# A change to a kernel

A Trainium2 kernel in raw Bass. Each change is traced through the code before it is run; then its result is given, and at the end why.

## The inputs

From the reference program:

~~~python
D_MODEL = 1024
BATCH = 1
SEQ = 256
DEPTH = 2
DN_HEADS = 8
DN_DK = 128
DN_DV = 128
DN_CONV = 4
DN_CHUNK = 64
SB_HEADS = 8
SB_DH = 64
SB_BLOCK = 128
D_FF = 3584
N_EXPERTS = 8
TOP_K = 2
MOE_BLOCK = 128
EPS = 1e-6
N_DENSE = (DEPTH + 1) // 2
N_MOE = DEPTH // 2
N_BRANCH = 2
DN_QK = DN_HEADS * DN_DK
DN_V = DN_HEADS * DN_DV
SB_W = SB_HEADS * SB_DH
_WIDTHS = (2 * DN_QK + DN_V, DN_V, DN_HEADS, DN_HEADS, SB_W, SB_W, SB_W, N_BRANCH * D_MODEL)
IN_COLS = sum(_WIDTHS)
SPLIT_AT = tuple(int(s) for s in np.cumsum(_WIDTHS)[:-1])
DEPTH_2 = 1
N_MEM = 256
SSD_D_INNER = D_MODEL
SSD_HEAD_DIM = 64
SSD_HEADS = SSD_D_INNER // SSD_HEAD_DIM
SSD_GROUPS = 4
SSD_HEADS_PER_GROUP = SSD_HEADS // SSD_GROUPS
SSD_STATE = 128
SSD_CONV = 4
SSD_CHUNK = 128
SSD_CONV_DIM = SSD_D_INNER + 2 * SSD_GROUPS * SSD_STATE
DIL_PAIRS = ((128, 1), (512, 4), (2048, 16))
DIL_HEADS_PER_GROUP = 4
DIL_HEAD_DIM = 64
DIL_HEADS = len(DIL_PAIRS) * DIL_HEADS_PER_GROUP
MEM_HEADS = 4
OFF_Z = 0
def setup_inputs(seed=0):
    out = dict(first_inputs(seed))
    for name, value in second_inputs(seed + 1).items():
        if name != "x":
            out[name + "_2"] = value
    return out
def setup_inputs(seed=0):
    import zlib
    import numpy as np
    out = dict(_drawn_inputs(seed))
    spreads = {}
    factors = {'dn_out_norm': 2.702,
     'router_b': 3.534,
     'dil_q_norm_w_2': 5.625,
     'dil_k_norm_w_2': 4.982,
     'mem_norm_w_2': 5.187,
     'mem_q_norm_w_2': 7.384,
     'mem_k_norm_w_2': 6.007,
     'ssd_conv_b_2': 8.0,
     'ssd_d_2': 8.0,
     'ssd_norm_w_2': 5.355,
     'norm_ffn_w_2': 3.814}
    for name, (base, spread) in spreads.items():
        noise = np.random.default_rng([zlib.crc32(name.encode()), seed]).standard_normal(out[name].shape)
        drawn = base * np.exp(spread * noise) if base else spread * noise
        out[name] = __import__('jax').numpy.asarray(drawn.astype(out[name].dtype))
    for name, factor in factors.items():
        out[name] = (out[name] * factor).astype(out[name].dtype)
    return out
~~~

## The kernel

This version passes the check below. Parts that the changes do not touch are left out, as marked.

~~~python
from contextlib import ExitStack
import numpy as np
import concourse.bass as bass
from concourse import mybir
F32 = mybir.dt.float32
U32 = mybir.dt.uint32
I32 = mybir.dt.int32
F32R = mybir.dt.float32r
ALU = mybir.AluOpType
ACT = mybir.ActivationFunctionType
AX = mybir.AxisListType
P = 128
T = 256
TT = T // P
D = 1024
KC = D // P
EPS = 1e-6
NEG = -1.0e30
R = 3
# ... lines 20 to 25 left out
NE = 8
# ... lines 27 to 44 left out
NK = 128
# ... lines 46 to 105 left out
class Kern:
# ... lines 107 to 117 left out
        self.ps = ctx.enter_context(nc.psum_tensor("psum_all", [P, 8, 512], F32))
# ... lines 119 to 132 left out
    def issue(self, sp, upto):
        upto = min(upto, len(self.value))
        for name, g0, n, loads, each in self.groups:
            lo, hi = max(self.issued, g0), min(upto, g0 + n)
# ... lines 137 to 174 left out
    def signals(self, n):
        return [next(self.sems) for _ in range(n)]
# ... lines 177 to 193 left out
def half(ps, b):
    return ps[:, b // 2, (b % 2) * T:(b % 2) * T + T]
# ... lines 196 to 204 left out
        self.squared, self.summed, self.mean, self.root, self.inverse, self.normed, self.ready, self.made, self.split = signals
# ... lines 206 to 242 left out
def project(k, name, src, norm, parts, h, dest, ahead=R, conv=None, extra=None):
    H = 2
    HALF = SLOT // 2
    with ExitStack() as ctx:
# ... lines 247 to 253 left out
        with k.stage(name) as st:
            block = st.block
            nm.begin(st.signals(9), half(k.ps, 12))
            high_made, low_made, copied, scaled, step, convolved, done = st.signals(7)
# ... lines 258 to 278 left out
            def _(pe):
                nm.sums(pe)
                for i, (g, blk) in enumerate(panels):
                    if i >= R:
                        pe.wait_ge(copied, i - R + 1)
                    hi = high[:, i % H].rearrange("p (c n) -> p c n", c=KC)
                    lo = k.low[:, g % R].rearrange("p (c n) -> p c n", c=KC)
# ... lines 286 to 373 left out
def place_rows(ps, rows, p0=0):
# ... lines 375 to 386 left out
def prologue(k):
    a = k.a
    with ExitStack() as ctx:
# ... lines 390 to 392 left out
        with k.stage("prologue") as st:
            block = st.block
            in_tables, in_rows, in_x, rows_zero, turned, moved, exp_a = st.signals(7)
# ... lines 396 to 465 left out
class ModulationSums:
# ... lines 467 to 492 left out
    def units(self, dve, s):
        if s + 1 >= len(self.upto):
            return
        for u in range(self.upto[s], self.upto[s + 1]):
            dve.wait_ge(self.arrived[u % self.n_buf], 16 * (u // self.n_buf + 1))
            for e in range(2):
                self.chunk(dve, u // 4, 2 * (u % 4) + e, self.buf[:, u % self.n_buf, e])
# ... lines 500 to 550 left out
def rms(k, name, src, out, scale, shift=None, upto=0):
    with ExitStack() as ctx:
        sq = k.sb(f"sq_{name}", [P, KC, T], ctx=ctx)
        rs = k.sb(f"rs_{name}", [P, T], ctx=ctx)
        with k.stage(name) as st:
            block = st.block
            squared, summed, mean, root, chain, done = st.signals(6)
# ... lines 558 to 629 left out
def delta_heads(k, l, gcol, grow, bcol, brow):
    n, ia, w, rows = DNH, 2 * l, k.wba[:, l], 16
    x = k.proj[:, Q0:Q0 + 16]
    with ExitStack() as ctx:
# ... lines 634 to 640 left out
        with k.stage(f"delta_heads{l}") as st:
            block = st.block
            projected, biased, act_chain, logged, dve_chain, sums, turned, turned_out, spread, moved, has_beta, cleared = st.signals(12)
            squared, summed, mean, root, inverse, unit_spread, unit = st.signals(7)
# ... lines 645 to 735 left out
def delta_rule(k, l):
    H = DNH
    SYS = [(c, hh) for c in range(TT) for hh in (0, 4)]
    with ExitStack() as ctx:
# ... lines 740 to 754 left out
        with k.stage(f"delta_products{l}") as st:
            block = st.block
            turned, taken, multiplied, spread, decayed, chain, facs, facs_e, in_level, ends, parted = st.signals(11)
# ... lines 758 to 819 left out
        with k.stage(f"delta_inverse{l}") as st:
            block = st.block
            masked, right, copied, both, updated = st.signals(5)
# ... lines 823 to 953 left out
    with ExitStack() as ctx:
        sq = k.sb(f"sq_out{l}", [P, 8, T], ctx=ctx)
        rs = k.sb(f"rs_out{l}", [P, T], ctx=ctx)
        with k.stage(f"delta_norm{l}") as st:
            block = st.block
            squared, summed, mean, root, inverse, spreaded, weighed, done = st.signals(8)
# ... lines 960 to 994 left out
def to_tokens(k, name, blk0, n, out):
    with k.stage(name) as st:
        turned, moved = st.signals(2)
# ... lines 998 to 1012 left out
class StickBreaking:
    W = T + P
    H = SBH
# ... lines 1016 to 1115 left out
def branches(k, name, parts, gates, wout, gate, ahead=R, H=2):
# ... lines 1117 to 1121 left out
    with ExitStack() as ctx:
# ... lines 1123 to 1134 left out
        with k.stage(name) as st:
            block = st.block
            opened, made, taken, chain, source_made, source_split, high_made, low_made, merged_made, merged_split = st.signals(10)
# ... lines 1138 to 1316 left out
class DenseSwiglu:
# ... lines 1318 to 1323 left out
    def bound(self, pe, first):
        for b in range(4):
            mm = pe.matmul(self.k.ps[:, 4 + b, :], self.zero[:, 0:P], self.zero[:], start=first, stop=not first,
                           skip_group_check=True)
        return mm
    def products(self, pe, it):
# ... lines 1330 to 1343 left out
        for j in range(4):
            pe.wait_ge(self.hidden, it * 4 + (j + 2))
            for d in range(KC):
                mm = pe.matmul(self.acc[d], w2[:, j, d * P:(d + 1) * P], self.hid[:, j], start=False, stop=False,
                               skip_group_check=True)
# ... lines 1349 to 1377 left out
def ffn(k, norm, gate):
    F = FF // 512
    HALF = SLOT // 2
    with ExitStack() as ctx:
# ... lines 1382 to 1390 left out
        with k.stage("ffn") as st:
# ... lines 1392 to 1394 left out
            zeroed, high_made, low_made, silued, gated, hid_made, hid_split, out_done, added = st.signals(9)
# ... lines 1396 to 1423 left out
            def _(pe):
# ... lines 1425 to 1432 left out
                def up(u):
                    for h in range(2):
                        if u > 0:
                            pe.wait_ge(gated, 2 * (u - 1) + h + 1)
                        for q in range(2):
                            pe.wait_ge(low_made, count(q, h, u))
                            hi, lo = (t[:, q, h].rearrange("p (c n) -> p c n", c=KC) for t in (high, low))
# ... lines 1440 to 1447 left out
                def down(u):
                    for h in range(2):
                        pe.wait_ge(low_made, count(2, h, u))
                        pe.wait_ge(hid_split, 2 * u + h + 1)
                        hi, lo = (t[:, 2, h].rearrange("p (b n) -> p b n", b=2) for t in (high, low))
                        for j in range(2):
                            for d in range(KC):
                                for w, x in ((hi, hid_high), (hi, hid_low), (lo, hid_high)):
                                    mm = pe.matmul(acc[d], w[:, j, d * P:(d + 1) * P], x[:, u % 2, 2 * h + j], start=False, stop=False,
                                                   skip_group_check=True)
# ... lines 1458 to 1544 left out
def moe(k, gate, weight, gathered, scatter, largest):
    F = FF // 512
    rounds = NE * F
    with ExitStack() as ctx:
# ... lines 1549 to 1555 left out
        with k.stage("moe") as st:
            block = st.block
            zeroed, out_done, added, w1_used, w3_used, down_used, *dense = st.signals(10)
            silued, hidden, turned, turned_high, copied, out_moved, tokens_high, tokens_in = st.signals(8)
            high_made, low_made = st.signals(R), st.signals(R)
# ... lines 1561 to 1613 left out
            def _(pe):
# ... lines 1615 to 1620 left out
                with pe.If(tokens <= P):
                    def up(e, f):
# ... lines 1623 to 1625 left out
                        for q in range(2):
                            pe.wait_ge((silued, hidden)[q], it + 1)
                            hi = high[:, q].rearrange("p (c n) -> p c n", c=KC)
                            lo = k.low[:, q].rearrange("p (c n) -> p c n", c=KC)
                            for c in range(KC):
                                if c % 4 == 0:
                                    pe.wait_ge(low_made[q], it * 2 + (c // 4 + 1))
# ... lines 1633 to 1637 left out
                    def turn(e, f):
                        it = e * F + f
                        pe.wait_ge(hidden, it + 2)
                        pe.wait_ge(copied, it + 1)
# ... lines 1642 to 1644 left out
                    def down(e, f):
                        it = e * F + f
                        pe.wait_ge(copied, it + 2)
                        if f == 0:
                            pe.wait_ge(out_moved, e + 1)
                        hi = high[:, 2].rearrange("p (b n) -> p b n", b=4)
                        lo = k.low[:, 2].rearrange("p (b n) -> p b n", b=4)
                        for j in range(4):
                            if j % 2 == 0:
                                pe.wait_ge(low_made[2], it * 2 + (j // 2 + 1))
# ... lines 1655 to 1675 left out
            def _(act):
# ... lines 1677 to 1679 left out
                with act.If(tokens <= P):
                    act.sem_inc(silued, 1)
                    act.sem_inc(out_moved, 1)
                    def split(q, it):
                        for h in range(2):
                            act.wait_ge(k.moe_in[q][h], it * 16 + (16 * F + 16))
                            act.activation(high[:, q, h * HALF:(h + 1) * HALF], k.ring[:, q, h * HALF:(h + 1) * HALF],
                                           ACT.Copy).then_inc(high_made[q], 1)
# ... lines 1688 to 1718 left out
            def _(dve):
                tokens = dve.value_load(largest[0:1, 0:1], min_val=0, max_val=T)
                dve.sem_inc(down_used, 4)
                with dve.If(tokens > P):
                    dve.sem_inc(mlp.hidden, 1)
                    over(dve, lambda e, it: mlp.gates(dve, e, it))
                with dve.If(tokens <= P):
                    dve.sem_inc(hidden, 1)
                    dve.sem_inc(turned, 1)
                    dve.sem_inc(copied, 1)
                    def split(q, it):
                        for h in range(2):
                            part = slice(h * HALF, (h + 1) * HALF)
                            dve.wait_ge(high_made[q], it * 2 + (h + 1))
                            dve.tensor_tensor(k.low[:, q, part], k.ring[:, q, part], high[:, q, part].bitcast(F32),
                                              ALU.subtract).then_inc(low_made[q], 1)
# ... lines 1735 to 1739 left out
                    def turned_part(it):
                        dve.wait_ge(turned_high, it + 1)
                        dve.tensor_tensor(turned_l[:], k.ps[:, 2, :].rearrange("p (j t) -> p j t", j=4), turned_h[:].bitcast(F32),
                                          ALU.subtract).then_inc(copied, 1)
# ... lines 1744 to 1760 left out
def router(k, weight, gathered, scatter, largest):
    with ExitStack() as ctx:
# ... lines 1763 to 1769 left out
        chosen = k.sb("token_chosen", [P, TT, NE], ctx=ctx)
# ... lines 1771 to 1776 left out
        with k.stage("router") as st:
            block = st.block
            scored, chain, apart, exped, weighed, turned, turned_out, spread, moved = st.signals(9)
# ... lines 1780 to 1806 left out
            def _(dve):
# ... lines 1808 to 1814 left out
                dve.tensor_tensor(pr[:, :, 1], top[:, :, 1], top[:, :, 0], ALU.subtract).then_inc(apart, 1)
                dve.wait_ge(exped, 1)
# ... lines 1817 to 1822 left out
                dve.tensor_tensor(wt[:], wt[:], w2[:], ALU.add).then_inc(weighed, 1)
# ... lines 1824 to 1828 left out
            def _(act):
                act.wait_ge(apart, 1)
                act.activation(pr[:, :, 1], pr[:, :, 1], ACT.Exp).then_inc(exped, 1)
# ... lines 1832 to 1834 left out
                act.activation(weight[:], place_rows(k.ps, P)[:, 8:16], ACT.Copy).then_inc(moved, 1)
        with k.stage("dispatch") as st:
            block = st.block
            ranked, chain, selected, rows_turned, rows_moved, weights_turned, bank_free, filled, moved = st.signals(9)
# ... lines 1839 to 1842 left out
            def _(pe):
# ... lines 1844 to 1847 left out
                pe.matmul(k.ps[:, 0, 2 * NE:3 * NE], k.ones, chosen[:, 1], start=False, stop=True).then_inc(ranked, 1)
# ... lines 1849 to 1858 left out
                for c in range(KC):
# ... lines 1860 to 1862 left out
                    if c > 1:
                        pe.wait_ge(moved, c - 1)
# ... lines 1865 to 1871 left out
            def _(dve):
                link = Chain(dve, chain)
                dve.wait_ge(ranked, 1)
# ... lines 1875 to 1883 left out
            def _(act):
# ... lines 1885 to 1889 left out
                for c in range(KC):
                    b = 6 if c % 2 == 0 else 2
                    act.wait_ge(filled, c + 1)
                    act.activation(gathered[:, :, c * P:(c + 1) * P], k.ps[:, b:b + 2, :].rearrange("p b (e s) -> p (b e) s", e=4), ACT.Copy).then_inc(moved, 1)
def memory_keys(k, mk, mv):
    with ExitStack() as ctx:
        mt = k.sb("memT", [P, KC, T], ctx=ctx)
        with ExitStack() as c2:
            rows = k.sb("mem_rows", [P, TT, D], ctx=c2)
            with k.stage("memory_load") as st:
                block = st.block
                in_mem, turned, moved = st.signals(3)
# ... lines 1902 to 1915 left out
                def _(act):
                    act.wait_ge(turned, 1)
                    act.activation(mt[:], place_rows(k.ps, P)[:, 0:KC], ACT.Copy).then_inc(moved, 1)
# ... lines 1919 to 1921 left out
        with k.stage("memory_k_move") as st:
            moved, = st.signals(1)
# ... lines 1924 to 1927 left out
            def _(act):
                act.activation(mk[:], k.proj[:, 0:6], ACT.Copy).then_inc(moved, 1)
        to_tokens(k, "memory_turn", 6, 6, mv)
def memory_unit(k, name, b0, w):
# ... lines 1932 to 1939 left out
    with ExitStack() as ctx:
# ... lines 1941 to 1943 left out
        with k.stage(name) as st:
            block = st.block
            squared, summed, mean, root, inverse, spreaded, done, paired = st.signals(8)
# ... lines 1947 to 1957 left out
            def _(pe):
# ... lines 1959 to 1961 left out
                mm.then_inc(summed, 1)
                pe.wait_ge(paired, 1)
                pe.wait_ge(inverse, 1)
                for b in range(6):
                    pe.matmul(half(k.ps, 8 + b), spread(b), rs[0:MH], start=True, stop=True).then_inc(spreaded, 1)
            @block.vector
            def _(dve):
                dve.wait_ge(summed, 1)
                dve.tensor_scalar(rs[0:MH], k.ps[0:MH, 0, 0:T], 1.0 / MD, EPS, ALU.mult, ALU.add).then_inc(mean, 1)
                dve.wait_ge(root, 1)
                dve.reciprocal(rs[0:MH], rs[0:MH]).then_inc(inverse, 1)
                for b in range(6):
# ... lines 1974 to 1976 left out
                    dve.scalar_tensor_tensor(x, x, k.col(w, b % 3, 1), half(k.ps, 8 + b), ALU.mult, ALU.mult).then_inc(done, 1)
def ssd(k):
    W = T + P
    with ExitStack() as ctx:
# ... lines 1981 to 1986 left out
        with k.stage("ssd_products") as st:
            block = st.block
            turned, multiplied, moved = st.signals(3)
# ... lines 1990 to 2003 left out
            def _(dve):
                dve.wait_ge(turned, 1)
                for i in range(TT):
                    src = place_rows(k.ps, P)[:, 0:8, i * P:(i + 1) * P].rearrange("p b (h e) -> p b h e", h=2)
                    dt = dtcol[:, i].rearrange("p (b h) -> p b h", b=8).unsqueeze(3).to_broadcast([P, 8, 2, 64])
                    dve.tensor_tensor(xdt[:, i].rearrange("p (b h e) -> p b h e", b=8, h=2), src, dt, ALU.mult).then_inc(moved, 1)
            @block.scalar
            def _(act):
                act.wait_ge(multiplied, 1)
                act.activation(cb[:], k.ps[:, 4:8, 0:W], ACT.Copy).then_inc(moved, 1)
        dec = k.sb("ssd_decay", [P, 4, W], ctx=ctx)
        with k.stage("ssd_heads") as st:
            block = st.block
            spread, placed, exped, chain, weights, out_ready, out_taken, opened = st.signals(8)
            H = SSH
# ... lines 2019 to 2022 left out
            def _(pe):
# ... lines 2024 to 2027 left out
                def mix(h):
# ... lines 2029 to 2034 left out
                    pe.matmul(o[:, P:T], xdt[:, 1, 64 * h:64 * h + 64], dec[:, h % 4, T:W], start=False, stop=True, skip_group_check=True).then_inc(out_ready, 1)
# ... lines 2036 to 2041 left out
            def _(dve):
                def place(h):
# ... lines 2044 to 2048 left out
                    dve.scalar_tensor_tensor(d[:, 0:P], r[:, 0:P], a0, k.neg_le, ALU.subtract, ALU.add).then_inc(placed, 1)
                    dve.tensor_scalar(d[:, P:T], r[:, P:T], a0, None, ALU.subtract).then_inc(placed, 1)
                    dve.scalar_tensor_tensor(d[:, T:W], r[:, P:T], a1, k.neg_le, ALU.subtract, ALU.add).then_inc(placed, 1)
                def times(h):
                    dve.wait_ge(exped, h + 1)
                    dve.tensor_tensor(dec[:, h % 4], dec[:, h % 4], cb[:, h // 4], ALU.mult).then_inc(weights, 1)
                def take(b):
                    dve.wait_ge(out_ready, 2 * b + 2)
                    dve.scalar_tensor_tensor(k.o[:, b], k.proj[:, XS0 + b], k.col("ssd_d", b, 1), k.ps[:, 4 + b % 2, 0:T],
                                             ALU.mult, ALU.add).then_inc(out_taken, 1)
# ... lines 2059 to 2066 left out
            def _(act):
                for h in range(H):
                    act.wait_ge(placed, 3 * h + 3)
                    act.activation(dec[:, h % 4], dec[:, h % 4], ACT.Exp).then_inc(exped, 1)
# ... lines 2071 to 2079 left out
def second_norms(k, masks, parts):
# ... lines 2081 to 2090 left out
    with ExitStack() as ctx:
# ... lines 2092 to 2102 left out
        with k.stage("second_norms") as st:
            block = st.block
            in_pos, in_masks, pos_f, positions, chain, angled, sined = st.signals(7)
# ... lines 2106 to 2136 left out
            def _(pe):
# ... lines 2138 to 2168 left out
                for b in range(4):
                    spread_mem(b, half(k.ps, (14, 15, 0, 1)[b])).then_inc(mem_spread, 1)
# ... lines 2171 to 2173 left out
                for b in range(4, 6):
                    spread_mem(b, half(k.ps, 2 + b - 4)).then_inc(mem_spread, 1)
                for g in range(SSG):
                    pe.matmul(half(k.ps, 4 + g), k.ident[:, SSD + g:SSD + g + 1].to_broadcast([P, P]), rs[:], start=True, stop=True).then_inc(ssd_spread, 1)
            @block.vector
            def _(dve):
# ... lines 2180 to 2187 left out
                link(dve.tensor_scalar(turn[:], turn[:], ROUND, None, ALU.add))
                link(dve.tensor_scalar(turn[:], turn[:], ROUND, None, ALU.subtract))
                for c in (PI_1, PI_2, PI_3):
                    link(dve.scalar_tensor_tensor(ang[:], turn[:], -c, ang[:], ALU.mult, ALU.add))
                dve.wait_ge(cleared, 1)
                for r0, n, bank, summed, count in ((DIL, 24, 0, dil_summed, 64), (SSD, SSG, 1, ssd_summed, 2 * P), (MEM, MH, 2, mem_summed, MD)):
                    dve.wait_ge(summed, 1)
                    dve.tensor_scalar(rs[r0:r0 + n], k.ps[r0:r0 + n, bank, 0:T], 1.0 / count, EPS, ALU.mult, ALU.add).then_inc(mean, 1)
                link(dve.tensor_scalar(sn[:], ang[:], PI_MAX, -PI_MAX, ALU.min, ALU.max))
                link(dve.tensor_scalar(cs[:], ang[:], float(np.pi / 2), None, ALU.add))
# ... lines 2198 to 2214 left out
                for b in range(4):
                    dve.wait_ge(mem_spread, b // 2 * 2 + 2)
                    unit_mem(b, half(k.ps, (14, 15, 0, 1)[b]))
                dve.wait_ge(sined, 2)
                for m in range(2):
# ... lines 2220 to 2224 left out
                    link(dve.tensor_tensor(y, y, tmp[:], ALU.add))
                for b in range(4, 6):
                    dve.wait_ge(mem_spread, 6)
                    unit_mem(b, half(k.ps, 2 + b - 4))
                dve.wait_ge(gated, 2)
                for b in range(8):
                    if b % 4 == 0:
                        dve.wait_ge(ssd_spread, b // 2 + 2)
                    dve.scalar_tensor_tensor(o[:, b], o[:, b], k.col("ssd_norm_2", b, 1), half(k.ps, 4 + b // 2), ALU.mult, ALU.mult).then_inc(ssd_done, 1)
class SoftmaxItems:
# ... lines 2235 to 2243 left out
    def begin(self, signals):
        (self.scored, self.taken, self.maxed, self.exped, self.chain, self.normed, self.turned, self.moved, self.mixed) = signals
        self.n_chain = 0
    def link(self, dve, ins):
        ins.then_inc(self.chain, 1)
        self.n_chain += 1
        dve.wait_ge(self.chain, self.n_chain)
# ... lines 2251 to 2254 left out
    def turn(self, pe, n):
        pe.wait_ge(self.normed, n + 1)
        if n:
            pe.wait_ge(self.moved, n)
# ... lines 2259 to 2261 left out
    def mix(self, pe, n):
        pe.wait_ge(self.moved, n + 1)
        self.mix_product(pe, n, self.pt).then_inc(self.mixed, 1)
    def largest(self, dve, n):
# ... lines 2266 to 2271 left out
        else:
            ins = dve.scalar_tensor_tensor(s[:, 0:w], self.scores[:, 0:w], self.scale, self.mask(n), ALU.mult, ALU.add)
# ... lines 2274 to 2278 left out
    def norm(self, dve, n):
        dve.wait_ge(self.exped, n + 1)
# ... lines 2281 to 2283 left out
        dve.tensor_scalar(s, s, r, None, ALU.mult).then_inc(self.normed, 1)
    def exp(self, act, n):
        act.wait_ge(self.maxed, n + 1)
        s = self.sc[:, n % 2, 0:self.width(n)]
        act.activation(s, s, ACT.Exp, bias=self.stats[:, 1, n % 2:n % 2 + 1], accum_out=self.stats[:, 2, n % 2:n % 2 + 1]).then_inc(self.exped, 1)
    def move(self, act, n):
# ... lines 2290 to 2292 left out
        act.activation(self.pt[:, 0:self.width(n)], self.turned_out[:, 0:self.width(n)], ACT.Copy).then_inc(self.moved, 1)
def attentions(k, mk, mv):
    with ExitStack() as ctx:
# ... lines 2296 to 2310 left out
        def mix(pe, n, pt):
            j, i = n // 2, n % 2
            r0 = 64 * (j % 2)
            out = half(k.ps, 12 + j // 2)[r0:r0 + 64, i * P:(i + 1) * P]
            for g in range(3):
                for kt in range(i + 1):
                    b = g * (i + 1) + kt
                    c0 = 64 * (4 * g + j)
                    mm = pe.matmul(out, vt[:, kt, c0:c0 + 64], pt[:, b * P:(b + 1) * P], start=(b == 0), stop=(b == 3 * (i + 1) - 1),
                                   skip_group_check=True)
# ... lines 2321 to 2323 left out
        def memory_score(pe, n, ps):
            pair, h, i = n // 4, n // 2 % 2, n % 2
            for m, (b, _, _, _) in enumerate(memory_pieces(n)):
# ... lines 2327 to 2329 left out
        def memory_mix(pe, n, pt):
            pair, h, i = n // 4, n // 2 % 2, n % 2
            for b, r0, nr, c0 in memory_pieces(n):
                out = half(k.ps, MEM_OUT[b])[r0:r0 + nr, i * P:(i + 1) * P]
                c = MD * (2 * pair + h) + c0
                for kt in range(2):
                    mm = pe.matmul(out, mv[:, kt, c:c + nr], pt[:, kt * P:(kt + 1) * P], start=(kt == 0), stop=(kt == 1),
                                   skip_group_check=True)
# ... lines 2338 to 2343 left out
        with k.stage("attentions") as st:
# ... lines 2345 to 2384 left out
            def _(act):
# ... lines 2386 to 2389 left out
                def take(pair):
                    act.wait_ge(mem.mixed, 4 * pair + 4)
                    for b in range(3):
                        act.activation(k.o[:, 10 + 3 * pair + b], half(k.ps, MEM_OUT[b]), ACT.Copy).then_inc(taken_out, 1)
# ... lines 2394 to 2414 left out
                for j in range(2):
                    act.activation(k.o[:, 8 + j], half(k.ps, 12 + j), ACT.Copy).then_inc(taken_out, 1)
PEER_RAW, PEER_HIGH, QUAD = 6, 3, 4
EXP_AT = 74
class PeerMemory:
    def __init__(self, k, ctx):
        self.k = k
        grid_at = -(-k.nc.sbuf_base // 32) * 32
        self.qt = k.nc.alloc_sbuf_tensor_at("peer_q", [P, 2 * PH, T], F32, offset=grid_at + 48 * 1024)
        project(k, "peer_queries", k.xT, (k.col("norm_ffn_2", 0, 8), None), [("peer_query", 4, 0)], k.h, self.qt, ahead=0)
        self.grid = k.sb("pair_grid", [P, NK, T], ctx=ctx)
        self.lists = k.sb("peer_lists", [P, 2, T], ctx=ctx)
        self.i2_minus = k.sb("peer_second_list", [P, T], F32R, ctx=ctx)
        self.ident, self.ones, self.iota = (k.sb(f"peer_{n}", [P, P], F32R, ctx=ctx) for n in ("ident", "ones", "iota"))
        def units(name, first, n, dt, shape=None):
            return k.nc.alloc_sbuf_tensor_at(name, shape or [P, n, D], dt, offset=k.ring_at + first * 4096)
        self.raw = units("expert_rows", 0, PEER_RAW, F32)
        self.low = units("expert_rows_low", 0, PEER_RAW, F32R)
# ... lines 2433 to 2438 stand in the diff
        self.coef_high = units("peer_coef_high", PEER_RAW + PEER_HIGH, 1, F32R, [P, 4, T])
        self.coef_low = units("peer_coef_low", PEER_RAW + PEER_HIGH + 1, 1, F32R, [P, 4, T])
        self.rows = k.nc.alloc_sbuf_tensor_at("out_rows", [P, TT, D], F32, offset=k.h_at)
        self.at = grid_at + 64 * 1024
        self.kn = self.place("peer_keys", [P, 2 * PH, P])
        self.kt = self.place("peer_keysT", [P, 2 * PH, NK])
        self.sc = self.place("peer_scores", [P, TT, 2 * PH, NK])
        self.at = grid_at + 104 * 1024
        self.v = self.place("peer_best", [P, TT, 2 * PH, TOPK])
        self.ix = self.place("peer_best_ix", [P, TT, 2 * PH, TOPK], U32)
        self.ixf = self.place("peer_best_ixf", [P, TT, 2 * PH, TOPK])
        self.top = self.place("peer_top", [P, TT, PH, TOPK])
        self.pos = self.place("peer_pos", [P, TT, PH, TOPK], U32)
        self.pa = self.place("peer_pos_a", [P, TT, PH, TOPK], U32)
# ... lines 2453 to 2458 left out
    def place(self, name, shape, dt=F32):
        t = self.k.nc.alloc_sbuf_tensor_at(name, shape, dt, offset=self.at)
        self.at += 4 * int(np.prod(shape[1:]))
        return t
    def load(self, sp, n):
        src = self.k.a["peer_down"][n] if n < NK else self.k.a["peer_up"][n - NK]
        sp.dma_start(self.raw[:, n % PEER_RAW], src).then_inc(self.k.experts_in[n % PEER_RAW], 16)
def loaded_units(n):
    return 16 * (n // PEER_RAW + 1)
def peer_scores(k, m):
    H = PH
    qt, kn, kt, sc = m.qt, m.kn, m.kt, m.sc
    with k.stage("peer_scores") as st:
        block = st.block
        in_keys, turned, moved, scored, scores_out, h_made, h_split = st.signals(7)
# ... lines 2474 to 2477 left out
        def _(sp):
            sp.dma_start(kn[:], k.a["peer_sub_keys_2"][0].rearrange("h c k d -> k (h c) d")).then_inc(in_keys, 16)
            for n in range(PEER_RAW):
# ... lines 2481 to 2484 left out
        def _(pe):
# ... lines 2486 to 2489 left out
            pe.wait_ge(moved, 1)
# ... lines 2491 to 2495 left out
        def _(act):
            act.activation(m.h_high[:], k.h, ACT.Copy).then_inc(h_made, 1)
            act.wait_ge(turned, 1)
            act.activation(kt[:], four(0), ACT.Copy).then_inc(moved, 1)
            for i in range(TT):
                act.wait_ge(scored, i + 1)
                act.activation(sc[:, i], four(4 * (1 - i)), ACT.Copy).then_inc(scores_out, 1)
        @block.vector
        def _(dve):
            dve.wait_ge(h_made, 1)
            dve.tensor_tensor(m.h_low[:], k.h, m.h_high[:].bitcast(F32), ALU.subtract).then_inc(h_split, 1)
            for dst, src, scale in ((m.ident, k.ident, 1.0), (m.ones, k.ones, 1.0), (m.iota, k.iota, 1.0 / P)):
                dve.tensor_scalar(dst[:], src, scale, None, ALU.mult).then_inc(h_split, 1)
def peer_values(k, m):
    H = PH
    v, ix, ixf, top, pos, pa, pf, key, stat, cand, hot = m.v, m.ix, m.ixf, m.top, m.pos, m.pa, m.pf, m.key, m.stat, m.cand, m.hot
    TURN_AT = 17 * PEER_RAW
# ... lines 2513 to 2519 stand in the diff
        @block.sync
        def _(sp):
            for n in range(PEER_RAW, NK + PEER_RAW):
                sp.wait_ge(summed, n - PEER_RAW + 1)
                m.load(sp, n)
# ... lines 2525 to 2535 stand in the diff
            with pe.Fori(0, TURN_AT // PEER_RAW) as it:
                for s in range(PEER_RAW):
                    product(pe, s, it)
            pe.wait_ge(chosen, 4)
            for n, src in enumerate((key[:, 0], key[:, 1], top[:])):
                for i in range(TT):
                    mm = pe.transpose(half(k.ps, 8 + n)[:, i * P:(i + 1) * P], src[:, i].rearrange("p h r -> p (h r)"), k.ident)
            mm.then_inc(turned, 1)
            for n in range(TURN_AT, NK):
# ... lines 2545 to 2551 stand in the diff
            for n in range(PEER_HIGH):
                high(n)
            for n in range(NK):
                if n == SCORES_END:
                    act.wait_ge(ranked, 1)
                if n == TURN_AT:
                    act.wait_ge(turned, 1)
                    act.activation(m.lists[:, 0], half(k.ps, 8), ACT.Copy).then_inc(moved, 1)
# ... lines 2560 to 2568 stand in the diff
        @block.vector
        def _(dve):
            link = Chain(dve, chain)
            def low(n):
# ... lines 2573 to 2578 stand in the diff
                link(dve.match_replace(src, vals[:, 0:8], src, -3.0e38))
                link(dve.max(vals[:, 8:16], src))
                link(dve.max_index(idx[:, 8:16], vals[:, 8:16], src))
            def rows(n):
                i, b = divmod(n, 2 * H)
                top16(m.sc[:, i, b], v[:, i, b], ix[:, i, b])
            def pairs(n):
                i, h = divmod(n, H)
                c = cand[:, h % 2]
                link(dve.tensor_tensor(c, col_bc(v[:, i, 2 * h], TOPK), row_bc(v[:, i, 2 * h + 1], TOPK), ALU.add))
                top16(c.rearrange("p a b -> p (a b)"), top[:, i, h], pos[:, i, h])
            flat = top[:].rearrange("p i h r -> p (i h) r")
            total = stat[:].rearrange("p i h -> p (i h)")
            f = hot[:].rearrange("p h r a -> p (h r) a")
# ... lines 2593 to 2597 left out
            def lift():
                link(dve.tensor_copy(stat[:], top[:, :, :, 0]))
                dve.tensor_tensor(flat, flat, col_bc(total, TOPK), ALU.subtract).then_inc(apart, 1)
            def norm():
                dve.wait_ge(exped, 1)
                link(dve.tensor_reduce(total, flat, AX.X, ALU.add))
                link(dve.reciprocal(stat[:], stat[:]))
                dve.tensor_tensor(flat, flat, col_bc(total, TOPK), ALU.mult).then_inc(normed, 1)
            def mark(n):
                side, i = divmod(n, TT)
                dve.wait_ge(chosen, n)
                link(dve.tensor_tensor(f, col_bc(pf[:, side, i].rearrange("p h r -> p (h r)"), TOPK), row_bc(k.iota[:, 0:TOPK], H * TOPK), ALU.is_equal))
            def take(n):
                side, i = divmod(n, TT)
                keys = ixf[:, i].rearrange("p (h c) r -> p h c r", c=2)[:, :, side, :].unsqueeze(2).to_broadcast([P, H, TOPK, TOPK])
                link(dve.tensor_tensor(hot[:], hot[:], keys, ALU.mult))
# ... lines 2614 to 2620 stand in the diff
                if n == 40:
                    dve.tensor_copy(ixf[:], ix[:]).then_inc(ranked, 1)
                    dve.wait_ge(ranked, 1)
                if 41 <= n < 73 and n % 2 == 1:
                    pairs((n - 41) // 2)
                if n == 73:
                    lift()
                if n == 74:
                    places()
                if n == EXP_AT + 2:
                    norm()
                if 77 <= n < 101:
                    if (n - 77) % 6 == 0:
                        mark((n - 77) // 6)
                    if (n - 77) % 6 == 2:
# ... lines 2636 to 2641 stand in the diff
    with k.stage("peer_grid") as st:
        block = st.block
        apart, squared, made_first, made_second, multiplied, weighed = st.signals(6)
        @block.gpsimd
        def _(pool):
            st.clear_last(pool)
        @block.scalar
        def _(act):
            def square(n):
                act.wait_ge(apart, n + 1)
                if n >= 4:
                    act.wait_ge(made_second, n - 3)
                act.activation(m.apart[:, n % 4], k.ps[:, 4 + n % 4, :], ACT.Square).then_inc(squared, 1)
            square(0)
            for n in range(N):
# ... lines 2657 to 2661 left out
                act.activation(m.second[:, n % 4].rearrange("p q j -> p (q j)"), m.apart[:, n % 4], ACT.Relu, bias=1.0,
                               scale=-1.0).then_inc(made_second, 1)
        @block.vector
        def _(dve):
# ... lines 2666 to 2673 left out
            for n in range(N):
# ... lines 2675 to 2677 left out
                z = m.grid[:, :, n * QUAD:(n + 1) * QUAD]
                dve.tensor_tensor(z, z, k.ps[:, n % 4, :].rearrange("p (q j) -> p j q", q=QUAD), ALU.mult).then_inc(weighed, 1)
        @block.tensor
        def _(pe):
            def distance(n):
# ... lines 2683 to 2685 left out
                pe.matmul(out, m.ident[:], col_bc(m.i2_minus[:, n * QUAD:(n + 1) * QUAD], NK), start=True, stop=False)
                pe.matmul(out, m.ones[:], row_bc(m.iota[:], QUAD), start=False, stop=True).then_inc(apart, 1)
# ... lines 2688 to 2690 left out
            for n in range(N):
# ... lines 2692 to 2697 left out
                for q in range(QUAD):
                    mm = pe.matmul(k.ps[:, n % 4, q * NK:(q + 1) * NK], m.first[:, n % 4, q], m.second[:, n % 4, q], start=True, stop=True)
                mm.then_inc(multiplied, 1)
def peer_mix(k, m, out):
    with ExitStack() as ctx:
        zrow = k.sb("zero_row", [1, P], ctx=ctx)
        with k.stage("peer_mix") as st:
            block = st.block
            zeroed, coef_high, coef_low, high_made, low_made, summed, out_done, moved, stored = st.signals(9)
# ... lines 2707 to 2713 left out
            def _(sp):
                for n in range(NK + PEER_RAW, 2 * NK):
                    sp.wait_ge(summed, n - NK - PEER_RAW + 1)
                    m.load(sp, n)
                for i in range(TT):
                    for d in range(2):
                        sp.wait_ge(moved, 2 * i + d + 1)
                        sp.dma_start(out[0, i * P:(i + 1) * P, d * 512:(d + 1) * 512], m.rows[:, i, d * 512:(d + 1) * 512]).then_inc(stored, 16)
                sp.wait_ge(stored, 16 * 2 * TT)
            def bound(pe, first):
                for b in range(4):
                    mm = pe.matmul(k.ps[:, 4 + b, :], zrow[:], k.ones[0:1, 0:1].to_broadcast([1, 512]), start=first, stop=not first,
                                   skip_group_check=True)
                return mm
            @block.tensor
            def _(pe):
                pe.wait_ge(zeroed, 1)
                bound(pe, True)
                for i in range(TT):
                    for c in range(KC):
                        pe.matmul(acc(i, c // 4)[:, (c % 4) * P:(c % 4 + 1) * P], k.xT[:, c, i * P:(i + 1) * P], k.ident,
                                  start=False, stop=False, skip_group_check=True)
                def unit(s, it):
                    n = it * 12 + s
                    pe.wait_ge(coef_low, n + 1)
                    pe.wait_ge(low_made, n + 1)
                    hi, lo = m.high[:, (NK + s) % PEER_HIGH], m.low[:, (NK + s) % PEER_RAW]
                    for i in range(TT):
                        ch = m.coef_high[:, s % 4, i * P:(i + 1) * P]
                        cl = m.coef_low[:, s % 4, i * P:(i + 1) * P]
                        for x, w in ((ch, hi), (ch, lo), (cl, hi)):
                            for d in range(2):
                                mm = pe.matmul(acc(i, d), x, w[:, d * 512:(d + 1) * 512], start=False, stop=False, skip_group_check=True)
                    mm.then_inc(summed, 1)
                with pe.Fori(0, NK // 12) as it:
                    for s in range(12):
                        unit(s, it)
                for s in range(NK % 12):
                    unit(s, NK // 12)
                bound(pe, False).then_inc(out_done, 1)
            @block.scalar
            def _(act):
                def high(n):
                    act.wait_ge(k.experts_in[(NK + n) % PEER_RAW], loaded_units(NK + n))
                    act.activation(m.high[:, (NK + n) % PEER_HIGH], m.raw[:, (NK + n) % PEER_RAW], ACT.Copy).then_inc(high_made, 1)
                def coef(n):
                    act.activation(m.coef_high[:, n % 4:n % 4 + 1], m.grid[:, n:n + 1], ACT.Copy).then_inc(coef_high, 1)
                for n in range(NK):
                    if n >= PEER_HIGH:
                        act.wait_ge(summed, n - PEER_HIGH + 1)
# ... lines 2764 to 2766 left out
                for i in range(TT):
                    for d in range(2):
                        act.activation(m.rows[:, i, d * 512:(d + 1) * 512], acc(i, d), ACT.Copy).then_inc(moved, 1)
            @block.vector
            def _(dve):
                for n in range(NK):
                    dve.wait_ge(coef_high, n + 1)
                    if n >= 4:
                        dve.wait_ge(summed, n - 3)
                    dve.tensor_tensor(m.coef_low[:, n % 4:n % 4 + 1], m.grid[:, n:n + 1], m.coef_high[:, n % 4:n % 4 + 1].bitcast(F32),
                                      ALU.subtract).then_inc(coef_low, 1)
                    dve.wait_ge(high_made, n + 1)
                    dve.tensor_tensor(m.low[:, (NK + n) % PEER_RAW], m.raw[:, (NK + n) % PEER_RAW], m.high[:, (NK + n) % PEER_HIGH].bitcast(F32),
                                      ALU.subtract).then_inc(low_made, 1)
def setup(k):
    a = k.a
    ring_at = -(-k.nc.sbuf_base // 32) * 32
    k.ring_at = ring_at
    k.ring = k.sb("weight_ring", [P, R, SLOT])
    k.low = k.nc.alloc_sbuf_tensor_at("weight_ring_low", [P, R, SLOT], F32R, offset=ring_at)
    k.xT = k.sb("residual", [P, KC, T])[:]
    k.h_at = -(-k.nc.sbuf_base // 32) * 32
# ... lines 2789 to 2924 left out
~~~

## The check

Each version is built for the chip and then run in the instruction-level simulator with its race detector on. The run must end, and the outputs must be finite and agree with the reference within bounds. A version can fail by a data race, a semaphore race, a deadlock, NaN or inf, wrong values, a read of memory that it has not written, or a refusal by the build. The simulator fills memory that was never written with NaN and refuses most reads of bytes that still belong to an earlier tile.

## Change 1, to the kernel above

~~~diff
--- before.py
+++ after.py
@@ -2433,6 +2433,8 @@
         self.high = units("expert_rows_high", PEER_RAW, PEER_HIGH, F32R)
         self.h_high = units("peer_h_high", PEER_RAW + PEER_HIGH, 2, F32R, [P, KC, T])
         self.h_low = k.nc.alloc_sbuf_tensor_at("peer_h_low", [P, KC, T], F32R, offset=k.h_at)
+        high_at = k.ring_at + (PEER_RAW + PEER_HIGH) * 4096
+        self.h_both = k.nc.alloc_sbuf_tensor_at("peer_h_both", [P, 2, (k.h_at - high_at) // 4], F32R, offset=high_at)
         self.first = units("peer_first", PEER_RAW, 2, F32, [P, 4, QUAD, NK])
         self.second = units("peer_second", PEER_RAW + 2, 2, F32, [P, 4, QUAD, NK])
         self.apart = units("peer_apart", PEER_RAW + 4, 2, F32, [P, 4, QUAD * NK])
@@ -2513,7 +2515,7 @@
     SCORES_END, LATE = 96 - 16, 104
     with k.stage("peer_values") as st:
         block = st.block
-        high_made, low_made, summed, gelued, chain, ranked, apart, exped, normed, chosen, turned, moved = st.signals(12)
+        high_made, low_made, summed, copied, joined, gelued, chain, ranked, apart, exped, normed, chosen, turned, moved = st.signals(14)
         @block.gpsimd
         def _(pool):
             st.clear_last(pool)
@@ -2525,11 +2527,11 @@
         def product(pe, s, it):
             n = it * PEER_RAW + s
             pe.wait_ge(low_made, n + 1)
-            pe.wait_ge(gelued, n + 1)
+            pe.wait_ge(joined, n + 1)
             for c in range(KC):
                 hi, lo = m.high[:, s % PEER_HIGH, c * P:(c + 1) * P], m.low[:, s, c * P:(c + 1) * P]
-                for q, (w, x) in enumerate(((hi, m.h_high), (hi, m.h_low), (lo, m.h_high))):
-                    mm = pe.matmul(half(k.ps, 2 * (s % 3)), w, x[:, c], start=(c == 0 and q == 0), stop=(c == KC - 1 and q == 2))
+                pe.matmul(k.ps[:, s % 3, :], hi, m.h_both[:, :, c * T:(c + 1) * T], start=(c == 0), stop=False, skip_group_check=True)
+                mm = pe.matmul(k.ps[:, s % 3, 0:T], lo, m.h_high[:, c], start=False, stop=(c == KC - 1), skip_group_check=True)
             mm.then_inc(summed, 1)
         @block.tensor
         def _(pe):
@@ -2545,7 +2547,6 @@
                 product(pe, n % PEER_RAW, n // PEER_RAW)
         @block.scalar
         def _(act):
-            act.sem_inc(gelued, 3)
             def high(n):
                 act.wait_ge(k.experts_in[n % PEER_RAW], loaded_units(n))
                 act.activation(m.high[:, n % PEER_HIGH], m.raw[:, n % PEER_RAW], ACT.Copy).then_inc(high_made, 1)
@@ -2560,9 +2561,11 @@
                     act.activation(m.lists[:, 1], half(k.ps, 10), ACT.Copy).then_inc(moved, 1)
                     act.activation(m.i2_minus[:], half(k.ps, 9), ACT.Copy, scale=-1.0).then_inc(moved, 1)
                 act.wait_ge(summed, n + 1)
+                act.activation(m.grid[:, n:n + 1], k.ps[:, n % 3, T:2 * T].unsqueeze(1), ACT.Copy).then_inc(copied, 1)
                 if n + PEER_HIGH < NK:
                     high(n + PEER_HIGH)
-                act.activation(m.grid[:, n:n + 1], half(k.ps, 2 * (n % 3)).unsqueeze(1), ACT.Gelu).then_inc(gelued, 1)
+                act.wait_ge(joined, n + 4)
+                act.activation(m.grid[:, n:n + 1], m.grid[:, n:n + 1], ACT.Gelu).then_inc(gelued, 1)
                 if n == EXP_AT:
                     act.wait_ge(apart, 1)
                     act.activation(top[:], top[:], ACT.Exp).then_inc(exped, 1)
@@ -2573,6 +2576,9 @@
                 dve.wait_ge(high_made, n + 1)
                 dve.tensor_tensor(m.low[:, n % PEER_RAW], m.raw[:, n % PEER_RAW], m.high[:, n % PEER_HIGH].bitcast(F32),
                                   ALU.subtract).then_inc(low_made, 1)
+            def join(n):
+                dve.wait_ge(copied, n + 1)
+                dve.tensor_tensor(m.grid[:, n], m.grid[:, n], k.ps[:, n % 3, 0:T], ALU.add).then_inc(joined, 1)
             def top16(src, vals, idx):
                 link(dve.max(vals[:, 0:8], src))
                 link(dve.max_index(idx[:, 0:8], vals[:, 0:8], src))
@@ -2614,7 +2620,10 @@
             def gather(n):
                 side, i = divmod(n, TT)
                 dve.tensor_reduce(key[:, side, i].rearrange("p h r -> p (h r)"), f, AX.X, ALU.add).then_inc(chosen, 1)
+            dve.sem_inc(joined, 3)
             for n in range(NK):
+                if n >= PEER_HIGH:
+                    join(n - PEER_HIGH)
                 low(n)
                 if n < 40 and n % 5 < 4:
                     rows(n // 5 * 4 + n % 5)
@@ -2636,6 +2645,8 @@
                         take((n - 77) // 6)
                     if (n - 77) % 6 == 4:
                         gather((n - 77) // 6)
+            for n in range(NK - PEER_HIGH, NK):
+                join(n)
 def peer_grid(k, m):
     N = T // QUAD
     i1, g = m.lists[:, 0], m.lists[:, 1]
~~~

### Trace

1. The hunks in order.
   - `PeerMemory`: adds `high_at` and `h_both`, an F32R name `[P, 2, (h_at - high_at)//4]` over the bytes of `h_high` and `h_low`.
   - Signals: adds `copied` and `joined`, 12 to 14.
   - `product`: waits `joined` in place of `gelued`. Three matmuls per `c` become two: one 512 columns wide into bank `s % 3`, one 256 wide into its first half.
   - Scalar start: `act.sem_inc(gelued, 3)` goes.
   - Scalar loop: copies `k.ps[:, n % 3, T:2 * T]` into grid row n (`copied`), runs `high(n + 3)`, waits `joined` n + 4, then applies Gelu in place on the grid row.
   - Vector: defines `join(n)`, grid row n plus bank `n % 3` first half, incrementing `joined`.
   - Vector loop: seeds `joined` with 3 and calls `join(n - 3)` at the head of iteration n; three joins follow the loop.

2. Does `h_both` reach the intended bytes? `h_high = units(..., PEER_RAW + PEER_HIGH, 2, ...)` starts at `ring_at + 9*4096`, which is `high_at`. Row 1 starts (h_at - high_at) bytes later, at `h_at`, where `h_low` is. Columns `c*T:(c+1)*T` match `h_high[:, c]` and `h_low[:, c]`. The step is inside the partition, not across partitions. `peer_scores` writes both names in full (`h_made`, `h_split`) before this stage. The bytes have a writer, though under the older names. Whether the builder objects to an F32R operand with no writer under its own name is not shown by any printed line.

3. Is the matmul arithmetic right? At c = 0 the wide matmul has `start=True` and clears the bits of the whole bank, as the Trainium skill's PSUM page gives the zero region, then writes columns 0..511. The second has `start=False` and adds lo·h_high to columns 0..255. At the end the first half holds hi·h_high + lo·h_high and the second half hi·h_low. Their sum is the former three-product sum. 512 fp32 columns fill exactly one bank. The stop flag at c = 7 covers only the first half; with `skip_group_check=True`, no printed line turns that into a refusal, and `stop` has no effect on the stored data.

4. Is a PSUM bank reused too early? The seed makes `joined` 3, so products 0, 1, 2 pass (1, 2, 3). Product 3 goes to bank 0 and needs 4, which is `join(0)` complete. `join(0)` waits `copied` 1, so both the ScalarE read of columns 256..511 and the VectorE read of columns 0..255 are over. A middle case: product 50, bank 2, needs 51, which is `join(47)`. The Fori period 6 is a multiple of 3, so `s % 3` equals `n % 3`. The two readers of one bank are ordered by `dve.wait_ge(copied, n + 1)`, so there is no ACT/DVE collision. Closed.

5. Are the grid row accesses ordered? Copy(n) writes, `join(n)` waits `copied` n + 1, Gelu(n) waits `joined` n + 4 = 3 + (n + 1), which is `join(n)` complete. Is row 80, over the score bytes, still guarded? `act.wait_ge(ranked, 1)` at n = `SCORES_END` = 80 comes before the copy. At n = 102 `turned` is waited, after `chosen` 4. Both guards still precede the write. Closed.

6. Do the removed `gelued` seed and waits leave a waiter? The only printed wait on it was in `product`, now on `joined`. `gelued` is incremented and never waited on in the stage. No stuck wait from that.

7. First trips of the new cycle between VectorE and ScalarE. DVE iterations 0, 1, 2 run `low` with highs 0, 1, 2, made before the ACT loop. DVE iteration 3 begins with `join(0)`, needing `copied` 1. PE has summed 0; ACT copies 0, then runs `high(3)`, then waits `joined` 4. DVE joins 0 and `low(3)` finds `high_made` 4. There is no cycle here: `join(0)` stands ahead of `low(3)` on the Vector queue and waits only for `copied` 1. In general DVE iteration n joins n - 3, so ACT's Gelu(m) cannot run until DVE has begun iteration m + 3.

8. That lag has to be set against the other handshakes between the two queues. DVE waiting on ACT elsewhere: `norm()` does `dve.wait_ge(exped, 1)`, called `if n == EXP_AT + 2`, so in iteration 76. ACT supplies `exped` in its iteration `if n == EXP_AT`, 74, placed after the Gelu:
   `act.wait_ge(joined, n + 4)`, then Gelu, then `act.wait_ge(apart, 1)` and the Exp with `.then_inc(exped, 1)`.

9. With numbers. ACT iteration 74 waits for `joined` >= 78. `joined` is 3 plus the number of joins done, so 78 needs 75 joins, `join(0)` to `join(74)`. `join(74)` is called at the head of DVE iteration 77. At DVE iteration 76 the head has called `join(73)`, giving 3 + 74 = 77. DVE then runs `low(76)`, for which `high(76)` was issued in ACT iteration 73 before its own joined wait, so it passes. DVE reaches `norm()` and waits `exped` 1. ACT has copied row 74 and issued `high(77)`, and stands at `joined` 78 with the value at 77.

10. Can anything break the tie? `joined` is incremented only by the DVE seed and by `join`, both on the Vector queue, which the Trainium skill's PSUM page calls strict FIFO; the wait in `norm` sits ahead of `join(74)`. `exped` is incremented only by the Exp in the ACT branch, behind the wait of 78. The ACT wait is likewise ahead in its own queue. PE can finish products 75 and 76 (needing `joined` 76 and 77), but product 77 lacks `low_made` 78. SP and GpSimd increment neither semaphore. Each queue waits for the other for ever.

11. Was this free of a cycle before? Formerly Gelu(74) needed only `summed` 75, and `low(74)` comes before DVE iteration 76, so `exped` could arrive. The join lag of three iterations exceeds the gap of two between `EXP_AT` and `norm`, and this cycle is new.

12. Remaining handshakes. `apart` comes from `lift()` at DVE 73, before the stall. `ranked` comes at DVE 40 and is wanted by ACT at 80: fine. `chosen` 4 comes at DVE 77 + 18 + 4 = 99, and its `join(96)` needs product 96 only, ahead of PE's wait: fine apart from never being reached. The last joins, 125..127, meet copies that need products 125..127, whose `joined` thresholds 126..128 are met by joins up to 124: fine.

13. Weighing: memory, arithmetic and bank reuse hold on the printed lines; the stop flag and the unnamed writer of `h_both` are only possible build objections. The wait cycle at ACT 74 / DVE 76 (`joined` 77 against 78, `exped` 0 against 1) holds on every schedule. The forecast is a deadlock in `peer_values`.

Verdict before the run: it deadlocks (chance of passing: 2 in 100).

### Result

The version read memory that it had not written, or went out of bounds.

~~~text
RuntimeError: Attempt to read data for sbuf tensor peer_h_both_21279 (id: 213) accessed memory that's potentially conflicting with
  - peer_h_high_21277 (line 2430, 
~~~

## Trying a fix

The message, cut after `(line 2430, `, says that a read through `peer_h_both` (id 213) met bytes conflicting with `peer_h_high`. The scalar queue writes `m.h_high[:]` and the vector queue `m.h_low[:]` in `peer_scores`; `product` then reads them through the added `h_both`, a third allocation that nothing writes. Step 2 saw the missing writer and left it open. A repair must make writes and reads use one tensor. Turning `h_high` and `h_low` into views of `h_both` does so for every use and keeps the wide matmul. Steps 8 to 10 hold a second fault: `norm()` in iteration 76 waits `exped` 1 while ACT 74 waits `joined` 78, with 77 present. `norm()` must follow `join(74)`, so it moves to iteration 77.

~~~diff
--- before.py
+++ after.py
@@ -2432,8 +2432,7 @@
         self.low = units("expert_rows_low", 0, PEER_RAW, F32R)
         self.high = units("expert_rows_high", PEER_RAW, PEER_HIGH, F32R)
-        self.h_high = units("peer_h_high", PEER_RAW + PEER_HIGH, 2, F32R, [P, KC, T])
-        self.h_low = k.nc.alloc_sbuf_tensor_at("peer_h_low", [P, KC, T], F32R, offset=k.h_at)
         high_at = k.ring_at + (PEER_RAW + PEER_HIGH) * 4096
         self.h_both = k.nc.alloc_sbuf_tensor_at("peer_h_both", [P, 2, (k.h_at - high_at) // 4], F32R, offset=high_at)
+        self.h_high, self.h_low = (self.h_both[:, i, 0:KC * T].rearrange("p (c t) -> p c t", c=KC) for i in range(2))
         self.first = units("peer_first", PEER_RAW, 2, F32, [P, 4, QUAD, NK])
         self.second = units("peer_second", PEER_RAW + 2, 2, F32, [P, 4, QUAD, NK])
@@ -2637,5 +2636,5 @@
                 if n == 74:
                     places()
-                if n == EXP_AT + 2:
+                if n == EXP_AT + 3:
                     norm()
                 if 77 <= n < 101:
~~~

Both views keep their addresses, so `h_both` owns the bytes it reads. At iteration 77 `join(74)` raises `joined` to 78 before `norm()`, and `chosen` 4 still comes later, at 99. Risks: a check by whole span could count the residual between the two rows as conflicting, and columns 256 to 511 never receive a stop flag, which the earlier fault may have hidden. Neither is shown by the cut message, so a pass is more likely than not. Chance of passing: 70 in 100.

The patched version passed the check.

The patched version passed the check and was not run on a chip. The two hunks ran together, so neither is proven alone. The views leave data and addresses as they were and settle the ownership of the bytes. Moving `norm()` cures the wait cycle. The Exp could instead stand before ScalarE's `joined` wait. Neither risk in the forecast stopped the run.

## Why change 1 failed

The rule that decides the reported fault stands in the check's text: the simulator "refuses most reads of bytes that still belong to an earlier tile". Before the change, each matmul read `h_high` or `h_low` under the name that had written it. The views change neither address nor order, and `h_made` and `h_split` come in the earlier stage; the printed lines show no wrong data on a chip from this fault.

For the second fault the rule is that a wait on another in-order queue must not stand ahead of an increment which that queue needs before it can give the awaited signal. Before the change Gelu had no wait on VectorE's joins. That cycle would stop a chip too; no run reached it.

The trace in hindsight. Step 2 went wrong. It wrote that "The bytes have a writer, though under the older names" and left the unnamed writer as a possible builder objection, although the check's text speaks of bytes that belong to an earlier tile. Setting that text beside the new `alloc_sbuf_tensor_at("peer_h_both", ...)`, whose printed access is a matmul read, decides the case before the run. Step 13 repeated the error by ranking this below the deadlock: the read is met at product 0, the cycle at ACT iteration 74.

Steps 8 to 11 hold on recount: 74 joins plus 3 give 77 against 78. That second fault is real in the code, was hidden by the earlier stop, and is absent from the patched version. Step 12's 99 and 126 to 128 also recount correctly.

To carry over. When a change adds an allocation over bytes that other allocations write, check that the bytes it reads were last written under its own name at each read, so that they do not still belong to another; making the older names views of it is one cure otherwise. Rank a fault at the first product above one met at iteration 74.
